# A change to a kernel

A Trainium2 kernel in raw Bass. Each change is traced through the code before it is run; then its result is given, and at the end why.

## The inputs

From the reference program:

~~~python
D_MODEL = 1024
BATCH = 1
SEQ = 256
DEPTH = 2
HEAD_DIM = 64
N_Q_HEADS = 8
N_KV_HEADS = 2
GQA_GROUP = N_Q_HEADS // N_KV_HEADS
ATTN_WIDTH = N_Q_HEADS * HEAD_DIM
KV_WIDTH = N_KV_HEADS * HEAD_DIM
WINDOW = 128
BLOCK = 128
CONV_WIDTH = D_MODEL - ATTN_WIDTH
CONV_KERNEL = 31
IN_PROJ_WIDTH = ATTN_WIDTH + 2 * KV_WIDTH + 2 * CONV_WIDTH
D_FF_DENSE = 2816
N_EXPERTS = 8
TOP_K = 2
D_FF_EXPERT = 3584
N_DENSE = (DEPTH + 1) // 2
N_MOE = DEPTH // 2
NORM_EPS = 1e-6
kernel_name = "hybrid_swa_sink_conformer_moe"
_drawn_inputs = setup_inputs
def setup_inputs(seed: int = 0) -> dict:
    key = jax.random.key(seed)
    ks = jax.random.split(key, 24)
    f32 = jnp.float32
    nrm = lambda k, shape, scale: jax.random.normal(k, shape, f32) * scale
    return {
        "x": nrm(ks[0], (BATCH, SEQ, D_MODEL), 1.0),
        "attn_norm_g": 1.0 + nrm(ks[1], (DEPTH, D_MODEL), 0.02),
        "w_in": nrm(ks[2], (DEPTH, D_MODEL, IN_PROJ_WIDTH), D_MODEL ** -0.5),
        "q_norm_g": 1.0 + nrm(ks[3], (DEPTH, HEAD_DIM), 0.02),
        "k_norm_g": 1.0 + nrm(ks[4], (DEPTH, HEAD_DIM), 0.02),
        "sinks": nrm(ks[5], (DEPTH, N_Q_HEADS), 0.5),
        "conv_w": nrm(ks[6], (DEPTH, CONV_KERNEL, CONV_WIDTH), CONV_KERNEL ** -0.5),
        "conv_b": nrm(ks[7], (DEPTH, CONV_WIDTH), 0.02),
        "conv_ln_g": 1.0 + nrm(ks[8], (DEPTH, CONV_WIDTH), 0.02),
        "conv_ln_b": nrm(ks[9], (DEPTH, CONV_WIDTH), 0.02),
        "w_out": nrm(ks[10], (DEPTH, D_MODEL, D_MODEL), D_MODEL ** -0.5),
        "ffn_norm_g": 1.0 + nrm(ks[11], (DEPTH, D_MODEL), 0.02),
        "dense_w_gate": nrm(ks[12], (N_DENSE, D_MODEL, D_FF_DENSE), D_MODEL ** -0.5),
        "dense_w_up": nrm(ks[13], (N_DENSE, D_MODEL, D_FF_DENSE), D_MODEL ** -0.5),
        "dense_w_down": nrm(ks[14], (N_DENSE, D_FF_DENSE, D_MODEL), D_FF_DENSE ** -0.5),
        "w_router": nrm(ks[15], (N_MOE, D_MODEL, N_EXPERTS), D_MODEL ** -0.5),
        "moe_w_gate": nrm(ks[16], (N_MOE, N_EXPERTS, D_MODEL, D_FF_EXPERT), D_MODEL ** -0.5),
        "moe_w_up": nrm(ks[17], (N_MOE, N_EXPERTS, D_MODEL, D_FF_EXPERT), D_MODEL ** -0.5),
        "moe_w_down": nrm(ks[18], (N_MOE, N_EXPERTS, D_FF_EXPERT, D_MODEL), D_FF_EXPERT ** -0.5),
    }
def setup_inputs(seed=0):
    import zlib
    import numpy as np
    out = dict(_drawn_inputs(seed))
    spreads = {}
    factors = {'q_norm_g': 3.058, 'k_norm_g': 5.324, 'sinks': 2.879}
    for name, (base, spread) in spreads.items():
        noise = np.random.default_rng([zlib.crc32(name.encode()), seed]).standard_normal(out[name].shape)
        drawn = base * np.exp(spread * noise) if base else spread * noise
        out[name] = __import__('jax').numpy.asarray(drawn.astype(out[name].dtype))
    for name, factor in factors.items():
        out[name] = (out[name] * factor).astype(out[name].dtype)
    return out
~~~

## The kernel

This version passes the check below. Parts that the changes do not touch are left out, as marked.

~~~python
from contextlib import ExitStack
import concourse.bass as bass
from concourse import mybir
F32 = mybir.dt.float32
F32R = mybir.dt.float32r
I32 = mybir.dt.int32
ALU = mybir.AluOpType
ACT = mybir.ActivationFunctionType
AX = mybir.AxisListType
P = 128
WINDOW = 128
RAW_RING = 6
# ... lines 13 to 15 left out
def hybrid_trunk(nc, x, attn_norm_g, w_in, q_norm_g, k_norm_g, sinks, conv_w, conv_b, conv_ln_g,
                 conv_ln_b, w_out, ffn_norm_g, dense_w_gate, dense_w_up, dense_w_down,
                 w_router, moe_w_gate, moe_w_up, moe_w_down, out):
    _, S, D = x.shape
    L, _, IN_W = w_in.shape
    HD = q_norm_g.shape[1]
    NH = sinks.shape[1]
    TAPS, CW = conv_w.shape[1], conv_w.shape[2]
    AW = NH * HD
    KVW = (IN_W - AW - 2 * CW) // 2
    NKV = KVW // HD
    DFF = dense_w_gate.shape[2]
    NE, EFF = moe_w_gate.shape[1], moe_w_gate.shape[3]
    NB = S // P
    KC = D // P
    CC = CW // P
    HP = NH // 2
    PAD = TAPS - 1
    QUAD = 32
# ... lines 35 to 42 stand in the diff
    DG = DFF // 256
    EG = EFF // 512
    S_FRONT = [0, FRONT_SLOTS + 3 * DG]
    S_DENSE = FRONT_SLOTS
# ... lines 47 to 52 left out
    with ExitStack() as ctx:
        def sb(name, shape, dt=F32):
            return ctx.enter_context(nc.sbuf_tensor(name, shape, dt))
        def sem(name):
            return ctx.enter_context(nc.semaphore(name))
        raw = sb("raw", [P, RAW_RING, SLOT])
# ... lines 59 to 67 stand in the diff
        v_sb = sb("v_sb", [P, NB, KVW])
        sc0 = sb("sc0", [P, NH, P + 1])
        work_a = sb("work_a", [P, 3072])
        work_b = sb("work_b", [P, NH * (2 * P + 1)])
# ... lines 72 to 75 left out
        mean_w = sb("mean_w", [P, P])
        tri = sb("tri", [P, P])
        pcol = sb("pcol", [P, 3, L, CC])
        taps = sb("taps", [P, L, TG, CC, 4])
        mask = sb("mask", [P, QUAD])
        qkg = sb("qkg", [P, 2, L])
        sink_b = sb("sink_b", [P, L, NH])
        eps_t = sb("eps_t", [P, 1])
# ... lines 84 to 91 left out
        wr = sb("wr", [P, KC, NE])
# ... lines 93 to 116 left out
        ps = ctx.enter_context(nc.psum_tensor("ps", [P, 8, 512], F32))
        MAX_OVER = (2 * S) // (P + 1)
        y_dram = nc.dram_tensor("y_slots", ((NE + MAX_OVER) * P, D), F32, kind="Internal").ap()
        zero_r = sb("zero_r", [P, P], F32R)
        CONST_LOADS = 16 * (3 + 4)
# ... lines 122 to 131 stand in the diff
        kdup = work_a[:, 512:1024].rearrange("p (b g r d) -> p b g r d", b=NB, g=NKV, r=2)
# ... lines 133 to 139 stand in the diff
        wconv = gnorm[:, :, :].rearrange("p h (i g m) -> p h i g m", i=TG, g=4)
        pT = work_a[:, :].rearrange("p (m h q) -> p m h q", m=3, h=NH)
        sc1 = work_b[:, :].rearrange("p (h s) -> p h s", h=NH)
        scores = [sc0[:, :, :], sc1]
        onehot = work_b[:, 0:NB * NE * P].rearrange("p (b e c) -> p b e c", b=NB, e=NE)
        hT_plain = work_a[:, 0:KC * S].rearrange("p (k t) -> p k t", k=KC)
        y_sb = work_a[:, 0:D]
        silu_t = work_a[:, 2048:2560]
        prod_t = work_a[:, 2560:3072]
        xg = [t.rearrange("p k (r c) -> p k r c", r=2) for t in hT]
        y_rows = raw[:, 0:4, 0:D]
# ... lines 151 to 161 left out
        w_used = sem("w_used")
# ... lines 163 to 168 left out
        rstd_done = sem("rstd_done")
        h_done = sem("h_done")
        h_turned = sem("h_turned")
        hT_high_done = sem("hT_high_done")
        hT_low_done = sem("hT_low_done")
        sig_done = sem("sig_done")
        glu_done = sem("glu_done")
        replicated = sem("replicated")
        wconv_built = sem("wconv_built")
        conv_done = sem("conv_done")
        conv_copied = sem("conv_copied")
        qk_sq_done = sem("qk_sq_done")
        v_done = sem("v_done")
        qk_ss_done = sem("qk_ss_done")
        qk_rms_done = sem("qk_rms_done")
# ... lines 184 to 188 left out
        max_done = sem("max_done")
# ... lines 190 to 196 left out
        cat_high_done = sem("cat_high_done")
        cat_low_done = sem("cat_low_done")
        ln_sum = sem("ln_sum")
        ln_step = sem("ln_step")
        ln_sq_done = sem("ln_sq_done")
        ln_sd_done = sem("ln_sd_done")
# ... lines 203 to 230 left out
        w_in_v = w_in.rearrange("l (k p) n -> l p k n", p=P)
# ... lines 232 to 240 left out
        VAL, GATE = AW + 2 * KVW, AW + 2 * KVW + CW
# ... lines 242 to 260 left out
        def _(sp):
            def load(s, src, k, i=None, per=0):
                if s >= RAW_RING:
                    sp.wait_ge(w_low_done, at(i, per, s - RAW_RING + 1))
                if i is not None:
                    sp.sem_inc(slot_claimed, 1)
                sp.dma_start(raw_slot(s, k), src).then_inc(landed[s % RAW_RING], 16)
            def front(l):
                b = S_FRONT[l]
                for j in range(2):
                    load(b + j, w_in_v[l, :, 4 * j:4 * j + 4, 0:512], 4)
# ... lines 272 to 287 stand in the diff
            def dense_down(s, row, i=None):
                load(s, dd_v[:, bass.ds(row, 2), :], 2, i, 6)
            def gate_up(s, e, g, i, per, half=(0, 1)):
                for n in half:
                    v = (eg_v, eu_v)[n]
                    for j in range(2):
                        load(s + 2 * n + j, v[e, :, 4 * j:4 * j + 4, 512 * g:512 * g + 512], 4, i, per)
            def down(s, e, g, i, per):
                for j in range(2):
                    load(s + j, ed_v[e, :, 4 * g + 2 * j:4 * g + 2 * j + 2, :], 2, i, per)
            def expert_steps(s, experts, following, i, per):
                groups = [(e, g) for e in experts for g in range(EG)]
                for n, (e, g) in enumerate(groups):
# ... lines 301 to 306 left out
            def constants():
                for r, v in enumerate((conv_b, conv_ln_g, conv_ln_b)):
                    sp.dma_start(vec_rows[L * CC * r:L * CC * (r + 1), :], v.rearrange("l (c p) -> (l c) p", p=P)).then_inc(consts_loaded, 16)
                for r in range(2):
                    for n, g in enumerate((q_norm_g, k_norm_g)):
                        sp.dma_start(vec_rows[VEC + n * L:VEC + (n + 1) * L, r * HD:(r + 1) * HD], g).then_inc(consts_loaded, 16)
                for l in range(L):
                    sp.dma_start(sink_b[:, l, :], bcast(sinks[l])).then_inc(sinks_loaded, 16)
                sp.dma_start(wr[:, :, :], w_router.rearrange("o (k p) e -> p (o k) e", p=P)).then_inc(sinks_loaded, 16)
            sp.dma_start(xr[:, 0, :], x_v[:, 0, :]).then_inc(x_loaded[0], 16)
# ... lines 317 to 324 stand in the diff
                    dense_down(S_DENSE + 4 + 3 * u, i * 4 + 2 * u, i)
            dense_down(S_DENSE + 3 * DG - 1, 2 * (DG - 1))
# ... lines 327 to 334 stand in the diff
                expert_steps(S_OVER + 4, (e,), None, m, OVER)
            with sp.Fori(0, NE // 2 - 1) as i:
                expert_steps(S_MOE + 4, (i * 2, i * 2 + 1), (i * 2 + 2, 0), i, PAIR)
            expert_steps(S_MOE + 4 + (NE // 2 - 1) * PAIR, (NE - 2, NE - 1), None, None, 0)
            overflow_passes(sp, passes_in_all(sp), one_pass)
            for t in range(NB):
                sp.wait_ge(combined, 2 * t + 2)
                sp.dma_start(out_v[:, t, :], xr[:, t, :]).then_inc(out_stored, 16)
            sp.wait_ge(out_stored, 16 * NB)
        @block.gpsimd
        def _(pool):
# ... lines 346 to 370 left out
            for l in range(L):
                for i in range(TG):
                    n = min(4, TAPS - 4 * i)
                    pool.dma_start(tap_rows[CG * i:CG * (i + 1), l, 0:QUAD * n].rearrange("g (j c) -> g j c", j=n),
                                   conv_w[l, 4 * i:4 * i + n, :].rearrange("j (g c) -> g j c", c=QUAD)).then_inc(taps_loaded, 16)
            def conv(l):
                pool.wait_ge(h_done, 4 * l + 2)
                pool.wait_ge(prm_ready, 4)
                for c in range(CC):
                    if c > 1:
                        pool.wait_ge(conv_done, CC * l + c - 1)
                    pool.tensor_tensor(wconv[:, c % 2], mask[:, :].unsqueeze(1).unsqueeze(1).to_broadcast([P, TG, 4, QUAD]),
                                       taps[:, l, :, c, :].unsqueeze(3).to_broadcast([P, TG, 4, QUAD]), ALU.mult).then_inc(wconv_built, 1)
                pool.wait_ge(conv_done, CC * (l + 1))
# ... lines 385 to 387 left out
            pool.memset(cacc[:, :, :], 0.0).then_inc(pool_consts, 1)
            pool.wait_ge(pool_consts, 13)
            for m in range(MAX_OVER):
                pool.dma_start(y_dram[(NE + m) * P:(NE + m + 1) * P, :], cacc[:, :, :].rearrange("p c t -> p (c t)")).then_inc(zeros_stored, 16)
# ... lines 392 to 411 left out
        def _(act):
            def high(s, i=None, per=0):
                act.wait_ge(landed[s % RAW_RING], at(i, per // RAW_RING * 16, 16 * (s // RAW_RING + 1)))
                if s >= PART_RING:
                    act.wait_ge(w_used, at(i, per, s - PART_RING + 1))
                act.activation(w_part[0][:, s % PART_RING, :], raw[:, s % RAW_RING, :], ACT.Copy).then_inc(w_high_done, 1)
            def norm(q, slots, split=True):
                for b in range(NB):
# ... lines 420 to 425 left out
                    act.activation(rms[:, q, b:b + 1], ss[:, q, b:b + 1], ACT.Sqrt, scale=1.0 / D, bias=eps_t[:, :]).then_inc(rms_done, 1)
                for j in range(KC // 2):
# ... lines 428 to 430 left out
                    src = ps[:, j, :].rearrange("p (k t) -> p k t", k=2)
                    if split:
                        act.activation(hT[0][:, 2 * j:2 * j + 2, :], src, ACT.Copy).then_inc(hT_high_done, 1)
                    else:
# ... lines 435 to 441 stand in the diff
                act.activation(warm[:, tables[0] - 1:tables[0]], eps_t[:, :], function)
            def front(l):
                b = S_FRONT[l]
# ... lines 445 to 450 left out
                act.wait_ge(w_used, b + 2)
                act.activation(q_sq, ps[:, 0:2, :], ACT.Square).then_inc(qk_sq_done, 1)
                high(b + 4)
                act.wait_ge(w_used, b + 3)
                kv = ps[:, 2, :].rearrange("p (b n) -> p b n", b=NB)
                act.activation(k_sq, kv[:, :, 0:KVW], ACT.Square).then_inc(qk_sq_done, 1)
                act.activation(v_sb[:, :, :], kv[:, :, KVW:2 * KVW], ACT.Copy).then_inc(v_done, 1)
# ... lines 458 to 472 stand in the diff
                    act.wait_ge(max_done, NB * l + t + 1)
                    for h in range(NH):
                        act.activation(scores[t][:, h, :], scores[t][:, h, :], ACT.Exp, bias=mx[:, t, h:h + 1],
# ... lines 476 to 486 stand in the diff
                conv_copy(l, 0)
# ... lines 488 to 503 stand in the diff
                for c in range(CC):
                    act.activation(cacc[:, c, :], cacc[:, c, :], ACT.Silu, scale=pcol[:, 1, l, c:c + 1],
                                   bias=pcol[:, 2, l, c:c + 1]).then_inc(silu_c, 1)
                    if c % 2:
                        act.wait_ge(silu_c, CC * l + c + 1)
                        act.activation(cat[0][:, CC + c - 1:CC + c + 1, :], cacc[:, c - 1:c + 1, :], ACT.Copy).then_inc(cat_high_done, 1)
                load_table(ACT.Sqrt)
            def gather_high(i, per, e):
                for j in range(2):
                    act.wait_ge(gathered, at(i, 2 * per, 2 * e + j + 1))
                    act.activation(xg[0][:, 4 * j:4 * j + 4, e % 2, :], ps[:, (3, 6)[j], :].rearrange("p (k c) -> p k c", k=4), ACT.Copy).then_inc(xg_high_done, 1)
            def expert_steps(s, n, e, experts, following, i, pers):
                per_s, per_n, per_e = pers
                for k in range(experts * EG):
# ... lines 518 to 522 left out
                    act.activation(act_part[0][:, k % 2, :], ps[:, 2, :], ACT.Copy).then_inc(act_high_done, 1)
                    if not last:
                        high(t + 3, i, per_s)
                        act.wait_ge(w_used, at(i, per_s, t + 2))
# ... lines 527 to 533 left out
                    if k % EG == EG - 1:
                        x_ = e + k // EG
                        act.wait_ge(w_used, at(i, per_s, t + (2 if last else 6)))
                        act.wait_ge(y_free, at(i, per_e, x_ + 1))
                        act.activation(y_sb, ps[:, 4:6, :].rearrange("p a n -> p (a n)"), ACT.Copy).then_inc(y_copied, 1)
# ... lines 539 to 545 left out
            act.wait_ge(w_used, b + 1)
# ... lines 547 to 549 left out
            act.activation(act_part[0][:, 0, :], prod_t, ACT.Copy).then_inc(act_high_done, 1)
            high(b + 4)
            with act.Fori(0, (DG - 1) // 2) as i:
                for u in range(2):
                    t = b + 2 + 3 * u
                    act.wait_ge(w_used, at(i, 6, t + 1))
# ... lines 556 to 559 left out
                    act.activation(act_part[0][:, 1 - u, :], prod_t, ACT.Copy).then_inc(act_high_done, 1)
# ... lines 561 to 570 left out
            act.wait_ge(w_used, S_MOE + 2)
# ... lines 572 to 577 left out
            def one_pass(e, m):
# ... lines 579 to 582 left out
                act.wait_ge(w_used, at(m, OVER, S_OVER + 2))
# ... lines 584 to 589 left out
        def _(dve):
# ... lines 591 to 595 left out
            def low(s, i=None, per=0):
                dve.wait_ge(w_high_done, at(i, per, s + 1))
                r, q = s % RAW_RING, s % PART_RING
                dve.tensor_tensor(w_part[1][:, q, :], raw[:, r, :], w_part[0][:, q, :], ALU.subtract).then_inc(w_low_done, 1)
            def norm(q, slots, split=True):
                if q > 0:
                    for b in range(NB):
                        if b == 0:
# ... lines 604 to 610 stand in the diff
                    link(dve.reciprocal(rstd[:, q, b:b + 1], rms[:, q, b:b + 1]))
                    dve.wait_ge(gain_loaded[q % 2], 16 * (q // 2 + 1))
                    dve.scalar_tensor_tensor(out=h_td[:, b, :], in0=xr[:, b, :], scalar=rstd[:, q, b:b + 1],
                                             in1=gnorm[:, q % 2, :], op0=ALU.mult, op1=ALU.mult).then_inc(h_done, 1)
                if split:
                    for j in range(KC // 2):
                        if q == 0 and j % 2 == 0:
                            low(slots[j // 2])
                        dve.wait_ge(hT_high_done, 4 * q + j + 1)
                        dve.tensor_tensor(hT[1][:, 2 * j:2 * j + 2, :], ps[:, j, :].rearrange("p (k t) -> p k t", k=2),
                                          hT[0][:, 2 * j:2 * j + 2, :], ALU.subtract).then_inc(hT_low_done, 1)
                if q > 0:
                    for slot in slots:
                        low(slot)
            def bias_and_max(l, t):
# ... lines 626 to 629 left out
                for h in range(NH):
                    m = head_place(h)
                    raw_s = ps[:, T1_BANK[m // per_bank] if t else 2 + m // per_bank, m % per_bank * n:(m % per_bank + 1) * n]
                    dve.scalar_tensor_tensor(out=scores[t][:, h, 0:n], in0=ndist[:, 2 * P - n:2 * P], scalar=2.0 ** (-8.0 * (h + 1) / NH),
                                             in1=raw_s, op0=ALU.mult, op1=ALU.add).then_inc(biased, 1)
# ... lines 635 to 637 left out
                dve.tensor_scalar(mx[:, t, :], mx[:, t, :], -1.0, None, ALU.mult).then_inc(max_done, 1)
            def normalise(l, t):
# ... lines 640 to 642 left out
                dve.tensor_tensor(scores[t][:, :, 0:n], scores[t][:, :, 0:n],
                                  pinv[:, t, :].unsqueeze(2).to_broadcast([P, NH, n]), ALU.mult).then_inc(probs_done, 1)
            def front(l):
                b = S_FRONT[l]
                if l == 0:
                    norm(0, (0, 1))
                    low(2)
                else:
                    norm(2, (b + 2,))
                low(b + 3)
                dve.wait_ge(qk_sq_done, 2 * l + 1)
                dve.tensor_reduce(qkss[:, 0:NB * NH], q_sq.rearrange("p b (h d) -> p (b h) d", d=HD), AX.X, ALU.add).then_inc(qk_ss_done, 1)
                low(b + 4)
                dve.wait_ge(qk_sq_done, 2 * l + 2)
                dve.tensor_reduce(qkss[:, NB * NH:], k_sq.rearrange("p b (h d) -> p (b h) d", d=HD), AX.X, ALU.add).then_inc(qk_ss_done, 1)
                dve.wait_ge(qk_rms_done, l + 1)
                link(dve.reciprocal(qkr[:, :], qkr[:, :]))
                kr = qkr[:, NB * NH:].rearrange("p (b g) -> p b g", b=NB).unsqueeze(3).to_broadcast([P, NB, NKV, HD])
                k_ps = ps[:, 2, :].rearrange("p (b m d) -> p b m d", b=NB, d=HD)[:, :, 0:NKV, :]
                for r in range(2):
                    dve.tensor_tensor(kdup[:, :, :, r, :], k_ps, kr, ALU.mult).then_inc(qk_ready, 1)
                q3 = q_n.rearrange("p b (h d) -> p (b h) d", d=HD)
                dve.tensor_tensor(q3, ps[:, 0:2, :].rearrange("p b (h d) -> p (b h) d", d=HD),
                                  qkr[:, 0:NB * NH].unsqueeze(2).to_broadcast([P, NB * NH, HD]), ALU.mult).then_inc(qk_ready, 1)
                if l == 0:
                    dve.wait_ge(prm_turned, 1)
                    dve.tensor_copy(taps[:, :, :, :, :].rearrange("p l i c g -> p (l i c g)"), ps[:, 3, 0:L * P]).then_inc(prm_ready, 1)
                    dve.tensor_copy(pcol[:, :, :, :].rearrange("p v l c -> p (v l c)"), ps[:, 3, L * P:L * P + VEC]).then_inc(prm_ready, 1)
# ... lines 671 to 694 stand in the diff
                low(b + 10)
                for c in range(0, CC, 2):
                    dve.wait_ge(cat_high_done, 4 * l + 3 + c // 2)
                    dve.tensor_tensor(cat[1][:, CC + c:CC + c + 2, :], cacc[:, c:c + 2, :], cat[0][:, CC + c:CC + c + 2, :], ALU.subtract).then_inc(cat_low_done, 1)
            def route():
                dve.wait_ge(routed, 1)
                link(dve.tensor_copy(lg[:, :, :], ps[:, 4, 0:NB * NE].rearrange("p (b e) -> p b e", b=NB)))
                mine = lg[:, :, :].unsqueeze(3).to_broadcast([P, NB, NE, NE])
                other = lg[:, :, :].unsqueeze(2).to_broadcast([P, NB, NE, NE])
                dve.tensor_tensor(cmp_a[:, :, :, :], other, mine, ALU.is_gt)
                link(dve.tensor_tensor(cmp_b[:, :, :, :], other, mine, ALU.is_equal))
                link(dve.tensor_tensor(cmp_b[:, :, :, :], cmp_b[:, :, :, :], tri8[:, :, :].unsqueeze(1).to_broadcast([P, NB, NE, NE]), ALU.mult))
# ... lines 707 to 712 left out
                for r in range(2):
                    link(dve.tensor_tensor(tmp8[:, r], selr[:, r], lg[:, :, :], ALU.mult))
                link(dve.tensor_reduce(top_l[:, :, :], tmp8[:, :, :, :], AX.X, ALU.add))
                dve.tensor_tensor(zt[:, :], top_l[:, 1], top_l[:, 0], ALU.subtract).then_inc(zdiff_done, 1)
                dve.wait_ge(counted, 1)
                link(dve.tensor_copy(pos[:, :, :], ps[:, 5, 0:NB * NE].rearrange("p (b e) -> p b e", b=NB)))
                link(dve.scalar_tensor_tensor(out=possel[:, :, :], in0=pos[:, :, :], scalar=1.0, in1=sel[:, :, :], op0=ALU.add, op1=ALU.mult))
                link(dve.tensor_scalar(possel[:, :, :], possel[:, :, :], -1.0, None, ALU.add))
                for e0, e1 in ((0, 1), (1, NE)):
                    for b in range(NB):
                        dve.tensor_tensor(onehot[:, b, e0:e1], iota_c[:, :].unsqueeze(1).to_broadcast([P, e1 - e0, P]),
                                          possel[:, b, e0:e1].unsqueeze(2).to_broadcast([P, e1 - e0, P]), ALU.is_equal).then_inc(onehot_done, 1)
            def place():
                link(dve.tensor_scalar(over_f[:, :], ps[:, 5, NB * NE:(NB + 1) * NE], float(P), None, ALU.is_gt))
                link(dve.tensor_copy(over_i[:, :], over_f[:, :]))
                link(dve.tensor_tensor(cmp_a[:, 0], tri8[:, :, :], over_f[:, :].unsqueeze(1).to_broadcast([P, NE, NE]), ALU.mult))
# ... lines 729 to 745 left out
            def gather_low(i, per, e):
                for j in range(2):
                    dve.wait_ge(xg_high_done, at(i, 2 * per, 2 * e + j + 1))
                    dst = xg[1][:, 4 * j:4 * j + 4, e % 2, :]
                    dve.tensor_tensor(dst, ps[:, (3, 6)[j], :].rearrange("p (k c) -> p k c", k=4),
                                      xg[0][:, 4 * j:4 * j + 4, e % 2, :], ALU.subtract).then_inc(xg_low_done, 1)
            def expert_steps(s, n, e, experts, following, i, pers):
                per_s, per_n, per_e = pers
                for k in range(experts * EG):
# ... lines 755 to 759 left out
                    dve.tensor_tensor(act_part[1][:, k % 2, :], ps[:, 2, :], act_part[0][:, k % 2, :], ALU.subtract).then_inc(act_low_done, 1)
# ... lines 761 to 767 left out
                    dve.wait_ge(w_used, at(i, per_s, t + 4))
                    dve.wait_ge(silu_done, at(i, per_n, DG + n + k + 2))
                    dve.tensor_tensor(prod_t, ps[:, 1, :], silu_t, ALU.mult).then_inc(prod_done, 1)
                    low(t + 6, i, per_s)
                    low(t + 7, i, per_s)
            dve.memset(eps_t[:, :], EPS).then_inc(dve_consts, 1)
            dve.memset(ones[:, :], 1.0).then_inc(dve_consts, 1)
            dve.memset(mean_w[:, :], 1.0 / CW).then_inc(dve_consts, 1)
            dve.memset(hpad[:, :, 0:PAD], 0.0).then_inc(dve_consts, 1)
            dve.memset(hpad[:, :, PAD + S:], 0.0).then_inc(dve_consts, 1)
            dve.memset(tap_rows[3 * QUAD:4 * QUAD, :, 3 * QUAD:4 * QUAD], 0.0).then_inc(dve_consts, 1)
            dve.memset(zero_r[:, :].bitcast(F32), 0.0).then_inc(dve_consts, 1)
            dve.wait_ge(ident_ready, 2)
            dve.tensor_reduce(mask[:, :], ident[:, :].rearrange("p (j c) -> p c j", c=QUAD), AX.X, ALU.add).then_inc(prm_ready, 1)
# ... lines 782 to 786 left out
            dve.wait_ge(w_used, b + 2)
            dve.wait_ge(silu_done, 1)
            dve.tensor_tensor(prod_t, ps[:, 1, :], silu_t, ALU.mult).then_inc(prod_done, 1)
            dve.wait_ge(act_high_done, 1)
            dve.tensor_tensor(act_part[1][:, 0, :], prod_t, act_part[0][:, 0, :], ALU.subtract).then_inc(act_low_done, 1)
            low(b + 4)
            with dve.Fori(0, (DG - 1) // 2) as i:
                for u in range(2):
                    t = b + 2 + 3 * u
                    low(t + 3, i, 6)
                    dve.wait_ge(w_used, at(i, 6, t + 2))
                    dve.wait_ge(silu_done, at(i, 2, u + 2))
                    dve.wait_ge(act_low_done, at(i, 2, u + 1))
                    dve.tensor_tensor(prod_t, ps[:, 2 * (1 - u) + 1, :], silu_t, ALU.mult).then_inc(prod_done, 1)
                    low(t + 4, i, 6)
                    dve.wait_ge(act_high_done, at(i, 2, u + 2))
                    dve.tensor_tensor(act_part[1][:, 1 - u, :], prod_t, act_part[0][:, 1 - u, :], ALU.subtract).then_inc(act_low_done, 1)
# ... lines 804 to 813 left out
            dve.wait_ge(w_used, S_MOE + 4)
            dve.wait_ge(silu_done, DG + 1)
            dve.tensor_tensor(prod_t, ps[:, 1, :], silu_t, ALU.mult).then_inc(prod_done, 1)
# ... lines 817 to 821 left out
            def one_pass(e, m):
                dve.tensor_scalar(pos[:, :, :], possel[:, :, :], -float(P), None, ALU.add).then_inc(shifted, 1)
                dve.wait_ge(shifted, m + 1)
                for b in range(NB):
                    dve.tensor_tensor(onehot[:, b], iota_c[:, :].unsqueeze(1).to_broadcast([P, NE, P]),
                                      pos[:, b, :].unsqueeze(2).to_broadcast([P, NE, P]), ALU.is_equal).then_inc(onehot_done, 1)
# ... lines 828 to 832 left out
                dve.wait_ge(w_used, at(m, OVER, S_OVER + 4))
                dve.wait_ge(silu_done, at(m, EG, DG + NE * EG + 1))
                dve.tensor_tensor(prod_t, ps[:, 1, :], silu_t, ALU.mult).then_inc(prod_done, 1)
# ... lines 836 to 838 left out
            for b in range(NB):
                for r in range(2):
# ... lines 841 to 843 left out
                    dve.scalar_tensor_tensor(out=xr[:, b, :], in0=y_rows[:, 2 * r + b, :], scalar=top_w[:, r, b:b + 1],
                                             in1=xr[:, b, :], op0=ALU.mult, op1=ALU.add).then_inc(combined, 1)
        @block.tensor
        def _(pe):
            def mm(out_, lhsT, rhs, start, stop=False):
                return pe.matmul(out_, lhsT, rhs, start=start, stop=stop, skip_group_check=True)
            def terms(out_, tokens, tidx, weights, widx, start, stop, weights_move=True):
                for n, (a, w) in enumerate(TERMS):
                    x_ = tokens[a][tidx]
                    w_ = weights[w][widx]
                    lhsT, rhs = (x_, w_) if weights_move else (w_, x_)
                    last = mm(out_, lhsT, rhs, start and n == 0, stop and n == 2)
                return last
            def slot(s, k, i=None, per=0):
                pe.wait_ge(w_low_done, at(i, per, s + 1))
                return [part_slot(0, s, k), part_slot(1, s, k)]
            def order(last_slot):
                return [(0, 0), (0, 1), (1, 0), (1, 1)] if last_slot else [(0, 0), (1, 0), (0, 1), (1, 1)]
            def norm_turn(q):
                for b in range(NB):
                    pe.wait_ge(h_done, 2 * q + b + 1)
                    for k in range(KC):
                        last = pe.transpose(ps[:, k // 2, (k % 2) * S + b * P:(k % 2) * S + (b + 1) * P],
# ... lines 867 to 869 left out
            def front(l):
                b = S_FRONT[l]
                norm_turn(2 * l)
                for j in range(2):
                    w = slot(b + j, 4)
                    pe.wait_ge(hT_low_done, 8 * l + 2 * j + 2)
                    for k in range(4):
                        for t in range(NB):
                            last = terms(ps[:, t, :], hT, (slice(None), 4 * j + k, slice(t * P, (t + 1) * P)), w, (slice(None), k, slice(None)),
                                         j == 0 and k == 0, j == 1 and k == 3)
                    last.then_inc(w_used, 1)
                w = slot(b + 2, 8)
                for k in range(8):
                    for t in range(NB):
                        last = terms(ps[:, 2, t * 2 * KVW:(t + 1) * 2 * KVW], hT, (slice(None), k, slice(t * P, (t + 1) * P)), w, (slice(None), k, slice(None)),
                                     k == 0 and t == 0, k == 7)
                last.then_inc(w_used, 1)
                if l == 0:
                    pe.wait_ge(consts_loaded, CONST_LOADS)
                    pe.wait_ge(taps_loaded, 16 * L * TG)
# ... lines 890 to 905 stand in the diff
                for t in range(NB):
                    for g in range(NKV):
                        last = pe.transpose(ps[:, 3, g * S + t * P:g * S + (t + 1) * P], kdup[:, t, g].rearrange("p r d -> p (r d)"), ident[:, :])
                last.then_inc(qk_turned, 1)
                pe.wait_ge(qk_ready, 3 * l + 3)
                for t in range(NB):
# ... lines 912 to 939 stand in the diff
                    last.then_inc(p_turned, 1)
                def attend(t):
                    pe.wait_ge(pT_done, 3 * l + (1, 3)[t])
# ... lines 943 to 980 stand in the diff
                project(2)
                pe.wait_ge(cat_low_done, 4 * l + 4)
                project(3)
            def dense_gate_up(s, u, i=None):
                for m in range(2):
                    w = slot(s + m, 8, i, 6)
                    for f in range(2):
                        for k in range(KC):
                            last = terms(ps[:, 2 * u + m, f * S:(f + 1) * S], hT, (slice(None), k, slice(None)), w, (slice(None), k, slice(f * P, (f + 1) * P)),
                                         f == 0 and k == 0, k == KC - 1, weights_move=False)
                    last.then_inc(w_used, 1)
            def dense_down(s, u, start, stop, i=None):
                w = slot(s, 2, i, 6)
                a = [t[:, u, :].rearrange("p (f t) -> p f t", f=2) for t in act_part]
                for t, f in order(stop):
                    for hf in range(2):
                        last = terms(ps[:, 4 + 2 * t + hf, :], a, (slice(None), f, slice(t * P, (t + 1) * P)), w, (slice(None), f, slice(hf * 512, (hf + 1) * 512)),
# ... lines 998 to 1000 left out
                last.then_inc(w_used, 1)
            def gather(i, per, e, e_reg):
                for j in range(2):
                    for k in range(4):
                        for b in range(NB):
                            last = mm(ps[:, (3, 6)[j], k * P:(k + 1) * P], h_td[:, b, (4 * j + k) * P:(4 * j + k + 1) * P],
                                      onehot[:, b, e_reg, :], k == 0 and b == 0, b == 1)
                    last.then_inc(gathered, 1)
            def gate_up(s, r, i, per):
                for m in range(2):
                    for j in range(2):
                        w = slot(s + 2 * m + j, 4, i, per)
                        for k in range(4):
                            last = terms(ps[:, m, :], xg, (slice(None), 4 * j + k, r, slice(None)), w, (slice(None), k, slice(None)),
                                         j == 0 and k == 0, j == 1 and k == 3)
                        last.then_inc(w_used, 1)
# ... lines 1017 to 1020 left out
            def expert_steps(s, n, e, experts, following, i, pers, e_reg):
                per_s, per_n, per_e = pers
                for k in range(experts * EG):
# ... lines 1024 to 1037 left out
                    for j in range(2):
# ... lines 1039 to 1044 left out
                        last.then_inc(w_used, 1)
# ... lines 1046 to 1078 left out
            mm(ps[:, 5, 2 * NE:3 * NE], ones[:, :], sel[:, 1, :], False, True).then_inc(counted, 1)
# ... lines 1080 to 1117 left out
~~~

## The check

Each version is built for the chip and then run in the instruction-level simulator with its race detector on. The run must end, and the outputs must be finite and agree with the reference within bounds. A version can fail by a data race, a semaphore race, a deadlock, NaN or inf, wrong values, a read of memory that it has not written, or a refusal by the build. The simulator fills memory that was never written with NaN and refuses most reads of bytes that still belong to an earlier tile.

## Change 1, to the kernel above

~~~diff
--- before.py
+++ after.py
@@ -35,8 +35,7 @@
     TG = (TAPS + 3) // 4
     CG = CW // QUAD
     REP = S + 4 * (TG - 1)
-    OUT_BANK = (0, 6)
-    T1_BANK = (0, 1, 6, 7)
+    T1_BANK = (0, 1, 4, 6)
     EPS = 1e-6
     assert NB == 2 and KC == 8 and CC == 4 and HD == 64 and NKV == 2 and NH == 8 and L == 2
     FRONT_SLOTS = 11
@@ -59,9 +58,9 @@
         w_part = [sb("w_high", [P, PART_RING, SLOT], F32R), sb("w_low", [P, PART_RING, SLOT], F32R)]
         xr = sb("xr", [P, NB, D])
         h_td = sb("h_td", [P, NB, D])
-        hT_both = sb("hT_both", [P, CG * REP], F32R)
+        hT_both = sb("hT_both", [P, 2 * KC * S], F32R)
         cat = [sb("cat_high", [P, KC, S], F32R), sb("cat_low", [P, KC, S], F32R)]
-        act_part = [sb("act_high", [P, 2, 512], F32R), sb("act_low", [P, 2, 512], F32R)]
+        act_both = sb("act_both", [P, CG // 2 * REP], F32R)
         gnorm = sb("gnorm", [P, 2, D])
         hpad = sb("hpad", [P, CC, PAD + S + 2])
         cacc = sb("cacc", [P, CC, S])
@@ -122,10 +121,10 @@
         DVE_CONSTS = 7
         GATHER_AT = 3
         h_flat = h_td[:, :, :].rearrange("p b d -> p (b d)")
-        sig = h_flat[:, 0:CC * S].rearrange("p (c t) -> p c t", c=CC)
+        sig = h_flat[:, D:D + CC * S].rearrange("p (c t) -> p c t", c=CC)
         q_n = h_flat[:, 0:NB * AW].rearrange("p (b n) -> p b n", b=NB)
         q_sq = h_flat[:, D:D + NB * AW].rearrange("p (b n) -> p b n", b=NB)
-        ln_sq = sig
+        ln_sq = h_flat[:, 0:CC * S].rearrange("p (c t) -> p c t", c=CC)
         ln_sd = h_flat[:, D:D + S]
         ln_r = h_flat[:, D + S:D + 2 * S]
         k_sq = work_a[:, 0:NB * KVW].rearrange("p (b n) -> p b n", b=NB)
@@ -133,7 +132,8 @@
         kT = work_a[:, 1024:1536].rearrange("p (g t) -> p g t", g=NKV)
         qT = work_a[:, 2048:3072].rearrange("p (j t) -> p j t", j=HP)
         hT = [hT_both[:, n * KC * S:(n + 1) * KC * S].rearrange("p (k t) -> p k t", k=KC) for n in range(2)]
-        hrep = hT_both[:, :].bitcast(F32).rearrange("p (c g s) -> p c g s", c=CC, g=4)
+        act_part = [act_both[:, n * 1024:(n + 1) * 1024].rearrange("p (u f) -> p u f", u=2) for n in range(2)]
+        hrep = [t[:, 0:CG // 2 * REP].bitcast(F32).rearrange("p (c g s) -> p c g s", c=2, g=4) for t in (act_both, hT_both)]
         tap_rows = work_b[:, 0:L * P].rearrange("n (l m) -> n l m", l=L)
         VEC = 3 * L * CC
         vec_rows = work_b[0:VEC + 2 * L, L * P:(L + 1) * P]
@@ -272,16 +272,17 @@
                 if l == 0:
                     constants()
                 load(b + 2, w_in_v[l, :, :, AW:AW + 2 * KVW], 8)
-                for n, col in enumerate((VAL, GATE)):
-                    for j in range(2):
-                        load(b + 3 + 2 * n + j, w_in_v[l, :, 4 * j:4 * j + 4, col:col + 512], 4)
+                for half in range(2):
+                    for n, col in enumerate((VAL, GATE)):
+                        load(b + 3 + 2 * half + n, w_in_v[l, :, :, col + half * CW // 2:col + (half + 1) * CW // 2], 8)
                 for j in range(4):
                     load(b + 7 + j, w_out_v[l, :, 2 * j:2 * j + 2, :], 2)
-            def replicate(l):
-                sp.wait_ge(glu_done, l + 1)
+            def replicate(l, half):
+                sp.wait_ge(glu_done, 2 * l + half + 1)
                 for j in range(4):
                     for g in range(4):
-                        sp.dma_start(hrep[QUAD * j:QUAD * (j + 1), :, g, :], hpad[QUAD * g:QUAD * (g + 1), :, j:j + REP]).then_inc(replicated, 16)
+                        sp.dma_start(hrep[half][QUAD * j:QUAD * (j + 1), :, g, :],
+                                     hpad[QUAD * g:QUAD * (g + 1), 2 * half:2 * half + 2, j:j + REP]).then_inc(replicated, 16)
             def dense_gate_up(s, col, i=None):
                 load(s, dg_v[:, :, bass.ds(col, 256)], 8, i, 6)
                 load(s + 1, du_v[:, :, bass.ds(col, 256)], 8, i, 6)
@@ -317,8 +318,9 @@
             sp.dma_start(gnorm[:, 0, :], bcast(attn_norm_g[0])).then_inc(gain_loaded[0], 16)
             sp.dma_start(xr[:, 1, :], x_v[:, 1, :]).then_inc(x_loaded[1], 16)
             front(0)
+            replicate(0, 0)
             dense_gate_up(S_DENSE, 0)
-            replicate(0)
+            replicate(0, 1)
             with sp.Fori(0, (DG - 1) // 2) as i:
                 for u in range(2):
                     dense_gate_up(S_DENSE + 2 + 3 * u, i * 512 + 256 * (u + 1), i)
@@ -327,8 +329,9 @@
             sp.wait_ge(h_done, 4)
             sp.dma_start(gnorm[:, 0, :], bcast(attn_norm_g[1])).then_inc(gain_loaded[0], 16)
             front(1)
+            replicate(1, 0)
             gate_up(S_MOE, 0, 0, None, 0, (0,))
-            replicate(1)
+            replicate(1, 1)
             gate_up(S_MOE, 0, 0, None, 0, (1,))
             def one_pass(e, m):
                 gate_up(S_OVER, e, 0, m, OVER)
@@ -435,7 +438,7 @@
                         act.activation(hT_plain[:, 2 * j:2 * j + 2, :], src, ACT.Copy).then_inc(hT_plain_done, 1)
             def conv_copy(l, c):
                 act.wait_ge(conv_done, CC * l + c // 2 * 2 + 2)
-                act.activation(cacc[:, c, :], ps[:, 4 + c // 2, c % 2 * S:(c % 2 + 1) * S], ACT.Identity, bias=pcol[:, 0, l, c:c + 1]).then_inc(conv_copied, 1)
+                act.activation(cacc[:, c, :], ps[:, 2 + c // 2, c % 2 * S:(c % 2 + 1) * S], ACT.Identity, bias=pcol[:, 0, l, c:c + 1]).then_inc(conv_copied, 1)
             tables = [0]
             def load_table(function):
                 tables[0] += 1
@@ -458,15 +461,18 @@
                 act.wait_ge(qk_ss_done, 2 * l + 2)
                 act.activation(qkr[:, :], qkss[:, :], ACT.Sqrt, scale=1.0 / HD, bias=eps_t[:, :]).then_inc(qk_rms_done, 1)
                 high(b + 5)
+                load_table(ACT.Sigmoid)
+                def gate(half):
+                    act.wait_ge(w_used, b + 5 + 2 * half)
+                    act.activation(sig[:, 2 * half:2 * half + 2, :], ps[:, 6 + half, :].rearrange("p (c t) -> p c t", c=2), ACT.Sigmoid).then_inc(sig_done, 1)
+                gate(0)
                 high(b + 6)
-                load_table(ACT.Sigmoid)
                 act.wait_ge(qk_turned, 2 * l + 1)
                 act.activation(kT[:, :, :], ps[:, 3, :].rearrange("p (g t) -> p g t", g=NKV), ACT.Copy, scale=qkg[:, 1, l:l + 1]).then_inc(qkT_done, 1)
                 act.wait_ge(qk_turned, 2 * l + 2)
                 act.activation(qT[:, :, :], ps[:, 0:2, :].rearrange("p a (j t) -> p (a j) t", j=2), ACT.Copy, scale=qkg[:, 0, l:l + 1]).then_inc(qkT_done, 1)
                 high(b + 7)
-                act.wait_ge(w_used, b + 7)
-                act.activation(sig, ps[:, 6:8, :].rearrange("p a (c t) -> p (a c) t", c=2), ACT.Sigmoid).then_inc(sig_done, 1)
+                gate(1)
                 load_table(ACT.Exp)
                 high(b + 8)
                 for t in range(NB):
@@ -476,11 +482,11 @@
                                        accum_out=psums[:, t, h:h + 1]).then_inc(exp_done, 1)
                 def turn_copied(m):
                     act.wait_ge(p_turned, 3 * l + m + 1)
-                    bank = (2, 0, 6)[m]
+                    bank = (0, 4, 6)[m]
                     act.activation(pT[:, m, :, :], ps[:, bank:bank + 2, :].rearrange("p a (h q) -> p (a h) q", h=4), ACT.Copy).then_inc(pT_done, 1)
                 def attended(t):
                     act.wait_ge(pv_done, NB * l + t + 1)
-                    act.activation(cat[0][:, 0:HP, t * P:(t + 1) * P], ps[:, 2 + t, :].rearrange("p (j q) -> p j q", j=HP), ACT.Copy).then_inc(cat_high_done, 1)
+                    act.activation(cat[0][:, 0:HP, t * P:(t + 1) * P], ps[:, t, :].rearrange("p (j q) -> p j q", j=HP), ACT.Copy).then_inc(cat_high_done, 1)
                 if l:
                     act.wait_ge(zeros_stored, 16 * MAX_OVER)
                 turn_copied(0)
@@ -488,16 +494,16 @@
                 conv_copy(l, 1)
                 attended(0)
                 high(b + 9)
+                turn_copied(1)
+                turn_copied(2)
                 conv_copy(l, 2)
                 conv_copy(l, 3)
-                turn_copied(1)
-                turn_copied(2)
                 attended(1)
                 load_table(ACT.Sqrt)
                 act.wait_ge(ln_step, 2 * l + 1)
                 act.activation(ln_sq, cacc[:, :, :], ACT.Square).then_inc(ln_sq_done, 1)
                 act.wait_ge(ln_sum, 2 * l + 2)
-                act.activation(ln_sd, ps[:, 5, 0:S], ACT.Sqrt, bias=eps_t[:, :]).then_inc(ln_sd_done, 1)
+                act.activation(ln_sd, ps[:, 3, 0:S], ACT.Sqrt, bias=eps_t[:, :]).then_inc(ln_sd_done, 1)
                 high(b + 10)
                 load_table(ACT.Silu)
                 act.wait_ge(ln_step, 2 * l + 2)
@@ -604,7 +610,7 @@
                             dve.wait_ge(block0_projected, q)
                         else:
                             dve.wait_ge(w_used, (S_DENSE, S_FRONT[1], S_MOE)[q - 1])
-                        bank = OUT_BANK[b] if q % 2 else 4 + 2 * b
+                        bank = 4 + 2 * b
                         dve.tensor_tensor(xr[:, b, :], xr[:, b, :], ps[:, bank:bank + 2, :].rearrange("p a n -> p (a n)"), ALU.add).then_inc(x_added, 1)
                 for b in range(NB):
                     dve.wait_ge(rms_done, 2 * q + b + 1)
@@ -671,24 +677,28 @@
                     dve.tensor_scalar(qkg[:, 0, :], ps[:, 3, L * P + VEC:L * P + VEC + L], HD ** -0.5, None, ALU.mult).then_inc(prm_ready, 1)
                     dve.tensor_copy(qkg[:, 1, :], ps[:, 3, L * P + VEC + L:L * P + VEC + 2 * L]).then_inc(prm_ready, 1)
                 low(b + 5)
+                def glu(half):
+                    dve.wait_ge(sig_done, 2 * l + half + 1)
+                    dve.tensor_tensor(hpad[:, 2 * half:2 * half + 2, PAD:PAD + S], ps[:, 4 + half, :].rearrange("p (c t) -> p c t", c=2),
+                                      sig[:, 2 * half:2 * half + 2, :], ALU.mult).then_inc(glu_done, 1)
+                glu(0)
                 low(b + 6)
-                low(b + 7)
-                dve.wait_ge(sig_done, l + 1)
-                dve.tensor_tensor(hpad[:, :, PAD:PAD + S], ps[:, 4:6, :].rearrange("p a (c t) -> p (a c) t", c=2), sig, ALU.mult).then_inc(glu_done, 1)
                 if l == 0:
                     dve.wait_ge(sinks_loaded, 16 * 3)
                 bias_and_max(l, 0)
                 bias_and_max(l, 1)
+                low(b + 7)
+                glu(1)
                 normalise(l, 0)
                 low(b + 8)
                 normalise(l, 1)
                 low(b + 9)
                 for t in range(NB):
                     dve.wait_ge(cat_high_done, 4 * l + t + 1)
-                    dve.tensor_tensor(cat[1][:, 0:HP, t * P:(t + 1) * P], ps[:, 2 + t, :].rearrange("p (j q) -> p j q", j=HP),
+                    dve.tensor_tensor(cat[1][:, 0:HP, t * P:(t + 1) * P], ps[:, t, :].rearrange("p (j q) -> p j q", j=HP),
                                       cat[0][:, 0:HP, t * P:(t + 1) * P], ALU.subtract).then_inc(cat_low_done, 1)
                 dve.wait_ge(ln_sum, 2 * l + 1)
-                dve.tensor_tensor(cacc[:, :, :], cacc[:, :, :], ps[:, 4, 0:S].unsqueeze(1).to_broadcast([P, CC, S]), ALU.subtract).then_inc(ln_step, 1)
+                dve.tensor_tensor(cacc[:, :, :], cacc[:, :, :], ps[:, 2, 0:S].unsqueeze(1).to_broadcast([P, CC, S]), ALU.subtract).then_inc(ln_step, 1)
                 dve.wait_ge(ln_sd_done, l + 1)
                 link(dve.reciprocal(ln_r, ln_sd))
                 dve.tensor_tensor(cacc[:, :, :], cacc[:, :, :], ln_r.unsqueeze(1).to_broadcast([P, CC, S]), ALU.mult).then_inc(ln_step, 1)
@@ -890,16 +900,16 @@
                     for m in range(L):
                         pe.transpose(ps[:, 3, m * P:(m + 1) * P], tap_rows[:, m, :], ident[:, :])
                     pe.transpose(ps[:, 3, L * P:L * P + VEC + 2 * L], vec_rows, ident[0:VEC + 2 * L, 0:VEC + 2 * L]).then_inc(prm_turned, 1)
-                def channels(m):
-                    for j in range(2):
-                        w = slot(b + 3 + 2 * m + j, 4)
-                        for c in range(CC):
-                            o = ps[:, 4 + 2 * m + c // 2, (c % 2) * S:(c % 2 + 1) * S]
-                            for k in range(4):
-                                last = terms(o, hT, (slice(None), 4 * j + k, slice(None)), w, (slice(None), k, slice(c * P, (c + 1) * P)),
-                                             j == 0 and k == 0 and c % 2 == 0, j == 1 and k == 3, weights_move=False)
-                        last.then_inc(w_used, 1)
-                channels(0)
+                def channels(half, m):
+                    w = slot(b + 3 + 2 * half + m, 8)
+                    for c in range(2):
+                        o = ps[:, 4 + 2 * m + half, c * S:(c + 1) * S]
+                        for k in range(KC):
+                            last = terms(o, hT, (slice(None), k, slice(None)), w, (slice(None), k, slice(c * P, (c + 1) * P)),
+                                         k == 0 and c == 0, k == KC - 1, weights_move=False)
+                    last.then_inc(w_used, 1)
+                channels(0, 0)
+                channels(0, 1)
                 if l == 0:
                     pe.wait_ge(prm_ready, 5)
                 pe.wait_ge(qk_ready, 3 * l + 2)
@@ -912,28 +922,31 @@
                     for j in range(HP):
                         last = pe.transpose(ps[:, j // 2, (j % 2) * S + t * P:(j % 2) * S + (t + 1) * P], q_n[:, t, j * P:(j + 1) * P], ident[:, :])
                 last.then_inc(qk_turned, 1)
-                channels(1)
+                channels(1, 0)
                 pe.wait_ge(qkT_done, 2 * l + 2)
                 pe.wait_ge(v_done, l + 1)
                 for t in range(NB):
                     n = P * (t + 1)
                     per_bank = 512 // n
                     if t:
-                        pe.wait_ge(sig_done, l + 1)
+                        pe.wait_ge(glu_done, 2 * l + 1)
                     for h in range(NH):
                         r, m = h % 2, head_place(h)
                         o = ps[:, T1_BANK[m // per_bank] if t else 2 + m // per_bank, (m % per_bank) * n:(m % per_bank + 1) * n]
                         last = mm(o, qT[r * HD:(r + 1) * HD, h // 2, t * P:(t + 1) * P], kT[r * HD:(r + 1) * HD, h // (NH // NKV), 0:n], True, True)
                     last.then_inc(scored, 1)
+                channels(1, 1)
                 def conv_chunk(c):
+                    if c % 2 == 0:
+                        pe.wait_ge(replicated, 16 * 16 * (2 * l + c // 2 + 1))
                     pe.wait_ge(wconv_built, CC * l + c + 1)
                     for i in range(TG):
                         for g in range(4):
-                            last = mm(ps[QUAD * g:QUAD * (g + 1), 4 + c // 2, c % 2 * S:(c % 2 + 1) * S], wconv[:, c % 2, i, g, :],
-                                      hrep[:, c, g, 4 * i:4 * i + S], i == 0, i == TG - 1)
+                            last = mm(ps[QUAD * g:QUAD * (g + 1), 2 + c // 2, c % 2 * S:(c % 2 + 1) * S], wconv[:, c % 2, i, g, :],
+                                      hrep[c // 2][:, c % 2, g, 4 * i:4 * i + S], i == 0, i == TG - 1)
                     last.then_inc(conv_done, 1)
                 def turn_probs(m):
-                    t, kb, bank = ((0, 0, 2), (1, 0, 0), (1, 1, 6))[m]
+                    t, kb, bank = ((0, 0, 0), (1, 0, 4), (1, 1, 6))[m]
                     pe.wait_ge(probs_done, NB * l + t + 1)
                     for h in range(NH):
                         last = pe.transpose(ps[:, bank + h // 4, (h % 4) * P:(h % 4 + 1) * P], scores[t][:, h, kb * P:(kb + 1) * P], ident[:, :])
@@ -943,38 +956,38 @@
                     for g in range(NKV):
                         for r in range(2):
                             h0 = g * (NH // NKV) + r
-                            o = ps[r * HD:(r + 1) * HD, 2 + t, 2 * g * P:(2 * g + 2) * P]
+                            o = ps[r * HD:(r + 1) * HD, t, 2 * g * P:(2 * g + 2) * P]
                             for kb in range(t + 1):
                                 last = mm(o, v_sb[:, kb, g * HD:(g + 1) * HD], pT[:, t + kb, h0:h0 + 3:2, :], kb == 0, kb == t)
                     last.then_inc(pv_done, 1)
-                pe.wait_ge(replicated, 16 * 16 * (l + 1))
+                pe.wait_ge(max_done, NB * l + 1)
                 conv_chunk(0)
                 conv_chunk(1)
                 turn_probs(0)
                 conv_chunk(2)
                 attend(0)
-                conv_chunk(3)
                 turn_probs(1)
                 turn_probs(2)
+                conv_chunk(3)
+                attend(1)
                 def project(j):
                     w = slot(b + 7 + j, 2)
                     for t, k in order(j == 3):
                         for hf in range(2):
-                            last = terms(ps[:, OUT_BANK[t] + hf, :], cat, (slice(None), 2 * j + k, slice(t * P, (t + 1) * P)), w, (slice(None), k, slice(hf * 512, (hf + 1) * 512)),
+                            last = terms(ps[:, 4 + 2 * t + hf, :], cat, (slice(None), 2 * j + k, slice(t * P, (t + 1) * P)), w, (slice(None), k, slice(hf * 512, (hf + 1) * 512)),
                                          j == 0 and k == 0, j == 3 and k == 1)
                         if j == 3 and (t, k) == (0, 1):
                             last.then_inc(block0_projected, 1)
                     last.then_inc(w_used, 1)
                 pe.wait_ge(conv_copied, CC * (l + 1))
                 for c in range(CC):
-                    last = mm(ps[:, 4, 0:S], mean_w[:, :], cacc[:, c, :], c == 0, c == CC - 1)
+                    last = mm(ps[:, 2, 0:S], mean_w[:, :], cacc[:, c, :], c == 0, c == CC - 1)
                 last.then_inc(ln_sum, 1)
-                attend(1)
                 pe.wait_ge(cat_low_done, 4 * l + 2)
                 project(0)
                 pe.wait_ge(ln_sq_done, l + 1)
                 for c in range(CC):
-                    last = mm(ps[:, 5, 0:S], mean_w[:, :], ln_sq[:, c, :], c == 0, c == CC - 1)
+                    last = mm(ps[:, 3, 0:S], mean_w[:, :], ln_sq[:, c, :], c == 0, c == CC - 1)
                 last.then_inc(ln_sum, 1)
                 project(1)
                 pe.wait_ge(cat_low_done, 4 * l + 3)
~~~

### Trace

**Step 1. Hunks in order.**
- `OUT_BANK` goes; `T1_BANK` becomes (0, 1, 4, 6).
- `hT_both` becomes 4096 wide; `act_both` (CG // 2 * REP) replaces two act tensors.
- `sig` moves to h_flat[D:2D]; `ln_sq` takes h_flat[0:D].
- `act_part` becomes views; `hrep` becomes two views, one in each buffer.
- SP: value/gate loads split by column half; `replicate(l, half)` waits `glu_done` 2l+half+1 and increments `replicated` per half; calls are split around the loads.
- ACT: `conv_copy` reads banks 2, 3; `gate(0)`, `gate(1)`; turned-probability banks (0, 4, 6); `attended` reads bank t; LN bank 3.
- DVE: residual banks 4+2b; `glu(0)`, `glu(1)`; attention and LN reads follow.
- PE: `channels(half, m)`; t=1 scores wait `glu_done`; conv waits `replicated` per half; banks and order move.

**Step 2. Sizes and views.** TG = 34//4 = 8, CG = 16, REP = 256+28 = 284. `act_both` has 8*284 = 2272 elements; act_part needs 2048. Each `hrep` view is 2*4*284 = 2272, and `hT_both` has 4096. The old total was 4544+2048 = 6592, the new one 6368, so space shrinks. The source `j:j + REP` ends at 3+284 = 287 of 288 columns. All fits.

**Step 3. Weight slots.** Half 0 loads VAL to b+3 and GATE to b+4; half 1 uses b+5 and b+6. `channels(half, m)` reads `b + 3 + 2 * half + m`, the same numbers. Each slot holds 8*256 = 2048 elements, as the kv slot does. Bank is 4+2m+half: (0,0)→4, (0,1)→6, (1,0)→5, (1,1)→7. `gate` reads 6+half and `glu` reads 4+half, which agree. Start is set only at k=0, c=0. The Trainium skill's PSUM page says that clears the whole bank's bits, so c=1's first matmul overwrites its own columns and later ones add. The sums are right.

**Step 4. Can the new waits deadlock?** `w_used` reaches b+3 after kv, b+5 after channels(0,1), b+7 after channels(1,1). `gate(0)` waits b+5; those channels need low(b+3) and low(b+4), both ahead of `glu(0)` on DVE. high(b+5) stands before `gate(0)`, so `low(b + 5)` is served. PE's t=1 scores wait `glu_done` 2l+1, met by `glu(0)` before `bias_and_max`. `gate(1)` waits b+7; channels(1,1) needs low(b+6), which is ahead of `bias_and_max`. On SP, load(b+10) needs `w_low_done` b+5, from low(b+4), before `replicate(0, 0)`. At l=0, slots 11 and 12 need `w_low_done` 6 and 7, both reached before `glu(1)`. PART_RING's value is left out; a ring of three gives high(b+8) a wait of b+6, which is met. No cycle shows.

**Step 5. Does moved `sig` overwrite live data?** It covers q_sq's bytes. ACT waits `qk_ss_done` 2l+2 before `gate(0)`, so DVE's reduction of q_sq is over. q_n occupies the other half and stays intact for the transposes. `ln_sd` overlaps sig, but it follows `ln_sum`, which follows the convolution, `replicated`, and both glu reads. `ln_sq` overwrites q_n after `qk_turned`. These are ordered.

**Step 6. PSUM reuse.** Scores t=1 enter 4 and 6 after glu(0), which itself follows gate(0). Scores t=0 sit in 2 and 3; convolution waits `max_done` NB*l+1, after their reads. turn_probs(0) takes 0, 1 after `probs_done`, which follows both score reads on DVE. attend(0) waits `pT_done` 3l+1, so bank 0 has been copied. turn_probs(1) uses 4, 5 after glu(1); turn_probs(2) uses 6, 7 after gate(1), since normalise follows glu(1). attend(1) writes bank 1 after `pT_done` 3l+3. conv_chunk(3) is in bank 3, and conv_copy(2) waits for all four chunks. The mean enters bank 2 after all `conv_copied`, the square mean enters bank 3, and projections use 4–7 after all turned copies. Bank sharing closes.

**Step 7. SBUF overlays.** hrep[0] replaces act_both. In layer 1, glu_done 3 descends from PE work after the dense part's act_part reads. hrep[1] replaces hT only after glu(1), gate(1), and `w_used` b+7, when the last hT matmul is done. After the convolution, ACT's `conv_done` wait protects both from new act_part and hT writes. No overlap is unordered, provided that the replicate waits really identify their DMAs.

**Step 8. Do they?** Each `replicate` issues 4*4 = 16 DMAs with `.then_inc(replicated, 16)`, 256 in total. PE's first wait is `pe.wait_ge(replicated, 16 * 16 * (2 * l + c // 2 + 1))`:
- l=0, c=0: 256, meant for half 0;
- l=0, c=2: 512, both halves;
- l=1, c=0: 768; l=1, c=2: 1024.

Could half-1 DMAs be in flight while half 0 is unfinished? SP issues half 0, then two loads, then waits `glu_done` 2. It never waits for `replicated`. glu(1) depends on `sig_done` 2, hence on channels(1,1), and on DVE's score work. PE finishes channels(1,1) before its `replicated` wait, so glu(1) does not depend on conv_chunk(0) passing. Nothing makes half 1's issue wait for half 0's landing.

Possible count: 15 half-0 DMAs give 240 and one early half-1 DMA gives 16, reaching 256 while one half-0 replica is missing. The Trainium skill's DMA page says completion is not FIFO per issuing engine and warns that two DMAs in flight sharing one semaphore can fill each other's count. The loads between them prove no order either: they wait on `w_low_done`, not on replication.

**Step 9. Might another line order it?** `max_done` NB*l+1 concerns scores only. `wconv_built` comes from Pool's filter build. Neither follows replication. The original single wait counted the whole group of 256 before reading, with no second group possible until later; splitting it creates an intermediate threshold. The 512 wait is sound, because all issued increments are then required, and layer 1's start is behind it. In layer 1, 768 has the same ambiguity with half 1's increments.

**Step 10. Weighing.** Arithmetic, space, banks and overlays close. The remaining fault is the intermediate wait on `replicated`, which different DMAs' increments can meet. Its consequence would be conv_chunk(0) reading act_both while a replica is still landing, but the semaphore ambiguity is the primary fault, and it exists whatever the timing. With the race detector on, the forecast is a semaphore race at the layer-0 value 256.

Verdict before the run: it fails with a semaphore race (chance of passing: 12 in 100).

### Result

The version failed with a semaphore race.

~~~text
SemaphoreRace: SP (I-103) increments semaphore 132:replicated from 256 to 272 and is not ordered after PE (I-4977)'s wait for it >= 256, which can be met by SP (I-82) (incremented it to 16), SP (I-83) (incremented it to 32), SP (I-84) (incremented it to 48), SP (I-85) (incremented it to 64), SP (I-86) (incremented it to 80), SP (I-87) (incremented it to 96), SP (I-88) (incremented it to 112), SP (I-89) (incremented it to 128), SP (I-90) (incremented it to 144), SP (I-91) (incremented it to 160), SP (I-92) (incremented it to 176), SP (I-93) (incremented it to 192), SP (I-94) (incremented it to 208), SP (I-95) (incremented it to 224), SP (I-96) (incremented it to 240), SP (I-97) (incremented it to 256) and also by SP (I-83) (incremented it to 32), SP (I-84) (incremented it to 48), SP (I-85) (incremented it to 64), SP (I-86) (incremented it to 80), SP (I-87) (incremented it to 96), SP (I-88
~~~

## Trying a fix

Step 8 found this fault at layer 0. I-82 to I-97 are half 0's sixteen DMAs, I-103 is half 1's first, and I-4977 is PE's wait for 256. The alternative set omits I-82 and is printed cut off. Each half needs its own semaphore, including at layer 1's 768.

~~~diff
--- before.py
+++ after.py
@@ -174,5 +174,5 @@
         sig_done = sem("sig_done")
         glu_done = sem("glu_done")
-        replicated = sem("replicated")
+        replicated = [sem(f"replicated{n}") for n in range(2)]
         wconv_built = sem("wconv_built")
         conv_done = sem("conv_done")
@@ -283,5 +283,5 @@
                     for g in range(4):
                         sp.dma_start(hrep[half][QUAD * j:QUAD * (j + 1), :, g, :],
-                                     hpad[QUAD * g:QUAD * (g + 1), 2 * half:2 * half + 2, j:j + REP]).then_inc(replicated, 16)
+                                     hpad[QUAD * g:QUAD * (g + 1), 2 * half:2 * half + 2, j:j + REP]).then_inc(replicated[half], 16)
             def dense_gate_up(s, col, i=None):
                 load(s, dg_v[:, :, bass.ds(col, 256)], 8, i, 6)
@@ -939,5 +939,5 @@
                 def conv_chunk(c):
                     if c % 2 == 0:
-                        pe.wait_ge(replicated, 16 * 16 * (2 * l + c // 2 + 1))
+                        pe.wait_ge(replicated[c // 2], 16 * 16 * (l + 1))
                     pe.wait_ge(wconv_built, CC * l + c + 1)
                     for i in range(TG):
~~~

Each wait now needs all 256 increments per layer of its own half. Layer 1 adds to either semaphore only after `glu_done` 3 or 4, which follows PE's layer-0 waits, so neither count is ambiguous. SP gains no wait, hence no new deadlock. One more semaphore is used, likely within the 256 on the core, of which some are reserved. A left-out use of `replicated`, or a data race hidden by the first fault, is the remaining risk; the printed overlays and banks appear ordered. Chance of passing: 88 in 100.

The patched version passed the check.

The pass confirms that separate counts end the reported race and that no further fault stops this version; the patched version was not run on a chip. The patch cures the fault and keeps the split overlap, at the price of one semaphore. "Each half needs its own semaphore" is too strong: an SP wait for half 0 before half 1's issue would also order it. No run tested layer 1's waits alone.

## Why change 1 failed

The deciding rule behind the message: an increment that a wait did not count, but that could help to meet it instead, must be ordered after that wait or after the increments it counted. The Trainium skill's DMA page says that completion is not FIFO per issuing engine. Before change 1 the wait for 256 * (l + 1) covered every DMA issued up to then. On a chip `conv_chunk(0)` could read `hrep[0]` before a replica lands, so harm is possible (not run).

The trace in hindsight. Steps 8 and 9 decided it, and both hold. Step 4 rested on a guessed ring of three, because PART_RING is left out. Step 7's order between dense-part reads and layer 1 relied partly on lines left out. The result confirms the wait at 256. It does not report the 768 wait that step 9 also named, though the same arithmetic applies. The patched version has neither ambiguity, and its pass shows that no deadlock, overlay or bank fault was found in the rest of change 1 on the simulator.

To carry over. When one group of DMAs with a single full-count wait is split into two groups, check whether the second can be issued both before the first group's wait has passed and before the whole first group has landed. If so, an intermediate threshold on a shared semaphore does not identify the first group.
